# A change to a kernel

A Trainium2 kernel in Tile for eight cores. Each change is traced through the code before it is run; then its result is given, and at the end why.

## The inputs

From the reference program:

~~~python
D_MODEL = 1024
BATCH = 1
SEQ = 256
DEPTH = 2
N_ATTN = (DEPTH + 1) // 2
N_LRU = DEPTH // 2
N_DENSE = (DEPTH + 1) // 2
N_MOE = DEPTH // 2
N_HEADS = 8
HEAD_DIM = D_MODEL // N_HEADS // 2
V_DIM = 2 * HEAD_DIM
Q_BLOCK = 128
SCALE = HEAD_DIM ** -0.5
NEG_INF = -1e30
NUM_BUCKETS = 32
MAX_EXACT = NUM_BUCKETS // 2
MAX_DISTANCE = 128
D_RNN = 1280
N_LRU_BLOCKS = 10
LRU_BLOCK = D_RNN // N_LRU_BLOCKS
CONV_WIDTH = 4
LRU_C = 8.0
D_FF = 2816
N_EXPERTS = 8
TOP_K = 2
D_FF_EXPERT = 3584
NORM_EPS = 1e-6
SUBLN_EPS = 1e-5
kernel_name = "hybrid_diffattn_rglru_moe"
~~~

The reference program's inputs, by name, type and shape, before any split over the cores:

~~~text
x: bfloat16 [1, 256, 1024]
norm_mix: bfloat16 [2, 1024]
norm_ffn: bfloat16 [2, 1024]
norm_final: bfloat16 [1024]
rel_bias: bfloat16 [32, 8]
attn_w_qkv: bfloat16 [1, 1024, 3072]
attn_w_o: bfloat16 [1, 1024, 1024]
attn_lambda_q1: bfloat16 [1, 64]
attn_lambda_k1: bfloat16 [1, 64]
attn_lambda_q2: bfloat16 [1, 64]
attn_lambda_k2: bfloat16 [1, 64]
attn_subln: bfloat16 [1, 128]
lru_w_in: bfloat16 [1, 1024, 2560]
lru_conv_w: bfloat16 [1, 4, 1280]
lru_conv_b: bfloat16 [1, 1280]
lru_gate_a_w: bfloat16 [1, 10, 128, 128]
lru_gate_a_b: bfloat16 [1, 1280]
lru_gate_x_w: bfloat16 [1, 10, 128, 128]
lru_gate_x_b: bfloat16 [1, 1280]
lru_lambda: bfloat16 [1, 1280]
lru_w_out: bfloat16 [1, 1280, 1024]
ffn_w_gate: bfloat16 [1, 1024, 2816]
ffn_w_up: bfloat16 [1, 1024, 2816]
ffn_w_down: bfloat16 [1, 2816, 1024]
moe_router: bfloat16 [1, 1024, 8]
moe_w_gate: bfloat16 [1, 8, 1024, 3584]
moe_w_up: bfloat16 [1, 8, 1024, 3584]
moe_w_down: bfloat16 [1, 8, 3584, 1024]
~~~

## The kernel

This version passes the check below. Parts that the changes do not touch are left out, as marked.

~~~python
import math
import ml_dtypes
import numpy as np
import concourse.bass as bass
from concourse import mybir
f32 = mybir.dt.float32
f16 = mybir.dt.float16
bf = mybir.dt.bfloat16
i32 = mybir.dt.int32
u32 = mybir.dt.uint32
AF = mybir.ActivationFunctionType
ALU = mybir.AluOpType
AX = mybir.AxisListType
ET = mybir.EngineType
ALL = [list(range(8))]
DEPTH = 3
W8 = ("core_a", "core_b", "hbm")
PAIR = ("core_a", "core_b")
AG = "R p f -> S p R f"
def input_shard_spec():
    return {
        "rel_bias": (None, W8),
# ... lines 23 to 34 left out
def _bucket_onehot():
    m = np.arange(384)
    n = 255 - m
    nn = np.maximum(n, 0)
    nf = np.maximum(nn, 1).astype(np.float32)
    large = 16 + (np.log(nf / np.float32(16)) / np.float32(math.log(8.0)) * np.float32(16)).astype(np.int32)
    large = np.minimum(large, 31)
    b = np.where(n < 0, 32, np.where(nn < 16, nn, large))
    oh = np.zeros((33, 384), ml_dtypes.bfloat16)
    oh[b, m] = 1.0
    return oh
def _gather(tc, pairs):
    with tc.collective(replica_groups=ALL, shared_outs=[e for e, _ in pairs], sems=len(pairs)) as cc:
        sems = cc.sems
        incs = [cc.remote_dma_broadcast_einops(e, m, remote_sem=s, repeat=AG) for (e, m), s in zip(pairs, sems)]
        for (e, _), s, i in zip(pairs, sems, incs):
            cc.wait_inc(s, i, acquire=[e])
class _Exchanges:
    def __init__(self, tc, outs):
        self.cm = tc.collective(replica_groups=ALL, shared_outs=outs, sems=len(outs))
        self.cc = self.cm.__enter__()
        self.sems = list(self.cc.sems)
    def send(self, pairs, **pattern):
        now = [(e, m, self.sems.pop(0)) for e, m in pairs]
        incs = [self.cc.remote_dma_broadcast_einops(e, m, remote_sem=s, **pattern) for e, m, s in now]
        for (e, _, s), i in zip(now, incs):
            self.cc.wait_inc(s, i, acquire=[e])
    def gather(self, pairs):
        self.send(pairs, repeat=AG)
    def alltoall(self, pairs):
        self.send(pairs, rearrange="R p S f -> S p R f")
    def close(self):
        self.cm.__exit__(None, None, None)
def _alltoall(tc, pairs):
    with tc.collective(replica_groups=ALL, shared_outs=[e for e, _ in pairs], sems=len(pairs)) as cc:
        sems = cc.sems
        incs = [cc.remote_dma_broadcast_einops(e, m, remote_sem=s, rearrange="R p S f -> S p R f") for (e, m), s in zip(pairs, sems)]
        for (e, _), s, i in zip(pairs, sems, incs):
            cc.wait_inc(s, i, acquire=[e])
def kernel(tc, ins, outs, tap=None):
    with tc.manual_schedule(engines={ET.PE, ET.Activation, ET.DVE, ET.SP, ET.Pool}):
        _body(tc, ins, outs, tap)
def _body(tc, ins, outs, tap):
    nc = tc.nc
    S, V, A, T, G = nc.sync, nc.vector, nc.scalar, nc.tensor, nc.gpsimd
    out = outs[0]
    def stt(o, i0, sc, i1, op0, op1, **k):
        return V.scalar_tensor_tensor(out=o, in0=i0, scalar=sc, in1=i1, op0=op0, op1=op1, **k)
    def dump(pool, ap, n):
        ob = pool.tile([128, n], bf, name="ob")
        V.tensor_copy(ob[:], ap)
        S.dma_start(out=out[0:128, 0:n], in_=ob[:])
    NT = [4 if l % 2 == 0 else 3 for l in range(8)]
    wgm, wum, wdm = {}, {}, {}
    DEP = mybir.DependencyInfo(mybir.DependencyClass.Sync, mybir.DependencyReason.DATA)
    issued = []
    def bulk(o, i, gate=None):
        d = S.dma_start(out=o, in_=i)
        if gate is not None:
            tc.add_manual_dep(d.ins, gate.ins.name, DEP, reason="behind an exchange")
        if len(issued) >= DEPTH:
            tc.add_manual_dep(d.ins, issued[-DEPTH].ins.name, DEP, reason="shallow queue")
        issued.append(d)
    pending = []
    def pump(n, gate=None):
        for j in range(min(n, len(pending))):
            bulk(*pending.pop(0), gate=gate if j < DEPTH else None)
    def load_expert(pool, l):
        e = par_s + l if l % 2 == 0 else l - par_s
        st = par_s * 3 if l % 2 == 0 else par_s * 4
        n = NT[l] * 128
        g = 0 if l == 7 else l
        wgm[l] = pool.tile([128, 8, n], bf, name="wgm%d" % l, tag="wgm%d" % g)
        wum[l] = pool.tile([128, 8, n], bf, name="wum%d" % l, tag="wum%d" % g)
        wdm[l] = pool.tile([128, NT[l], 1024], bf, name="wdm%d" % l, tag="wdm%d" % g)
        for w, nm in ((wgm, "moe_w_gate"), (wum, "moe_w_up")):
            src = ins[nm][0, bass.ds(e, 1), :, bass.ds(st * 128, n)].rearrange("e (k p) f -> p (e k) f", p=128)
            for q in range(2):
                pending.append((w[l][:, 4 * q:4 * q + 4, :], src[:, 4 * q:4 * q + 4, :]))
        src = ins["moe_w_down"][0, bass.ds(e, 1), bass.ds(st * 128, n), :].rearrange("e (k p) f -> p (e k) f", p=128)
        for q in range(0, NT[l], 2):
            w = min(2, NT[l] - q)
            pending.append((wdm[l][:, q:q + w, :], src[:, q:q + w, :]))
    with tc.sbuf_pool(name="keep", bufs=1) as keep, tc.psum_pool(name="jp", bufs=1) as jp:
        wz = keep.tile([128, 512], bf, name="wz")
        V.memset(wz[:], 0.0)
        jk = jp.tile([128, 512], f32, name="jk")
        def warm(n):
            for _ in range(n):
                T.matmul(jk[:], lhsT=wz[:, 0:128], rhs=wz[:], start=True, stop=True)
        NEARLY = 5
        with tc.sbuf_pool(name="pre", bufs=1) as pre:
            idf = keep.tile([128, 128], f32, name="idf")
            G.memset(idf[:], 1.0)
            G.affine_select(out=idf[:], in_=idf[:], pattern=[[-1, 128]], compare_op=ALU.is_equal, fill=0.0, base=0, channel_multiplier=1)
            rbv = pre.tile([33, 1], bf, name="rbv")
            V.memset(rbv[32:33, :], -1e30)
            onef = keep.tile([128, 128], f32, name="onef")
            V.memset(onef[:], 1.0)
            oneb = keep.tile([128, 128], bf, name="oneb")
            V.memset(oneb[:], 1.0)
            n05 = keep.tile([128, 2], f32, name="n05")
            V.memset(n05[:], -0.5)
            idb = keep.tile([128, 128], bf, name="idb")
            V.tensor_copy(idb[:], idf[:])
            idh = keep.tile([128, 128], f16, name="idh")
            V.tensor_copy(idh[:], idf[:])
            io = keep.tile([128, 512], f16, name="io")
            G.iota(io[:], pattern=[[1, 512]], base=0, channel_multiplier=0, allow_small_or_imprecise_dtypes=True)
            iof = keep.tile([128, 8], f32, name="iof")
            G.iota(iof[:], pattern=[[1, 8]], base=0, channel_multiplier=0, allow_small_or_imprecise_dtypes=True)
            tri = keep.tile([128, 128], bf, name="tri")
# ... lines 147 to 149 left out
            oh = pre.tile([33, 384], bf, name="oh")
            x_sb = keep.tile([128, 2, 1024], bf, name="x_sb", tag="x3all")
            rows0 = pre.tile([8, 128], bf, name="rows0")
# ... lines 153 to 163 left out
            wqkv = pre.tile([128, 8, 3, 128], bf, name="wqkv")
# ... lines 165 to 167 left out
            rows = pre.tile([20, 128], bf, name="rows")
            lam4 = pre.tile([1, 4, 64], bf, name="lam4")
# ... lines 170 to 174 left out
            cols0 = pre.tile([128, 8], f32, name="cols0")
            cols = keep.tile([128, 20], f32, name="cols")
            x1T = pre.tile([128, 256], f32, name="x1T")
            x2T = pre.tile([128, 256], f32, name="x2T")
            oT_all = pre.tile([128, 8, 256], f16, name="oT_all", tag="xa")
            xall_f = pre.tile([128, 8, 256], f16, name="xall_f", tag="xb")
            sall_f = pre.tile([128, 8, 2], f32, name="sall_f")
            sall_l = pre.tile([128, 8, 2], f32, name="sall_l")
            dgc = pre.tile([128, 2, 4, 128], f16, name="dgc")
            xpad = pre.tile([128, 2, 260], f16, name="xpad")
            norm_at = {}
            def finish_norm(pool, sall, tag):
                s2 = pool.tile([128, 2], f32, name="s2_" + tag)
                norm_at[tag] = V.tensor_reduce(out=s2[:], in_=sall.rearrange("p r h -> p h r"), axis=AX.X, op=ALU.add)
                V.tensor_scalar(out=s2[:], in0=s2[:], scalar1=1.0 / 1024, scalar2=1e-6, op0=ALU.mult, op1=ALU.add)
                r = pool.tile([128, 2], f32, name="r_" + tag)
                G.tensor_tensor(out=r[:], in0=s2[:], in1=n05[:], op=ALU.pow)
                return r
            def spread(pool, ps, r, tag):
                d = pool.tile([128, 2, 128], f32, name="d_" + tag)
                for h in range(2):
                    V.tensor_scalar_mul(d[:, h, :], idf[:], r[:, h:h + 1])
                for h in range(2):
                    T.matmul(ps[:, h * 128:(h + 1) * 128], lhsT=onef[:], rhs=d[:, h, :], start=True, stop=True)
            tl = keep.tile([128, 2], f32, name="tl")
            def preload(func):
                A.activation(tl[:, 0:1], onef[:, 0:1], func)
            def sumsq(pool, ps, xT, tag):
                sq = pool.tile([128, 256], bf, name="sq_" + tag)
                A.activation(sq[:], xT, AF.Square)
                for h in range(2):
                    T.matmul(ps[:, h:h + 1], lhsT=sq[:, h * 128:h * 128 + 128], rhs=oneb[:, 0:1], start=True, stop=True)
                st = pool.tile([128, 2], f32, name="st_" + tag)
                norm_at["st_" + tag] = V.tensor_copy(st[:], ps[:, 0:2])
                return st
            with tc.psum_pool(name="ps0", bufs=1) as ps0, tc.sbuf_pool(name="at", bufs=1) as at:
                warm(5)
                gp = ps0.tile([1, 384], f32, name="gp", tag="m")
                T.matmul(gp[:], lhsT=rbv[:], rhs=oh[:], start=True, stop=True)
                gb = at.tile([1, 384], bf, name="gb")
                V.tensor_copy(gb[:], gp[:])
                bias = at.tile([128, 384], bf, name="bias")
# ... lines 217 to 220 left out
                par_t = keep.tile([128, 1], f32, name="par_t")
                par = par_t[:]
                wo = pre.tile([128, 8, 128], bf, name="wo")
                bulk(wo[:], ins["attn_w_o"][0].rearrange("(k p) f -> p k f", p=128))
                wgu = [keep.tile([128, 8, 384], bf, name="wgu%d" % j, tag=("wgm5", "wum5")[j]) for j in range(2)]
# ... lines 226 to 228 left out
                wd = keep.tile([128, 3, 1024], bf, name="wd", tag="wdm5")
                bulk(wd[:, 0:2, :], ins["ffn_w_down"][0, 0:256, :].rearrange("(t p) f -> p t f", p=128))
                bulk(wd[0:96, 2, :], ins["ffn_w_down"][0, 256:352, :])
                win = pre.tile([128, 8, 4, 128], bf, name="win")
# ... lines 233 to 235 left out
                gxw = pre.tile([128, 2, 2, 128], bf, name="gxw")
                bulk(gxw[:, :, 0, :], ins["lru_gate_a_w"][0, bass.ds(blk0, 2)].rearrange("b p f -> p b f"))
                bulk(gxw[:, :, 1, :], ins["lru_gate_x_w"][0, bass.ds(blk0, 2)].rearrange("b p f -> p b f"))
                wout = pre.tile([128, 10, 128], bf, name="wout")
                bulk(wout[:], ins["lru_w_out"][0].rearrange("(k p) f -> p k f", p=128))
                gf1 = keep.tile([128, 128], bf, name="gf1")
                S.dma_start(out=gf1[:], in_=ins["norm_ffn"][1:2, :].to_broadcast([128, 128]))
                gfo = keep.tile([128, 128], bf, name="gfo")
                S.dma_start(out=gfo[:], in_=ins["norm_final"][:].unsqueeze(0).to_broadcast([128, 128]))
                S.dma_start(out=par, in_=pti[bass.ds(par_s, 1), :].to_broadcast([128, 1]))
                rt = pre.tile([128, 8], bf, name="rt")
# ... lines 247 to 249 left out
                ss = at.tile([128, 2], f32, name="ss")
                junk = at.tile([128, 2, 1024], bf, name="junk")
                pc = ps0.tile([128, 8], bf, name="pc", tag="m")
# ... lines 253 to 256 left out
                xT_ps = [ps0.tile([128, 4, 256], bf, name="xT_ps%d" % i) for i in range(2)]
                xgT = at.tile([128, 8, 256], f16, name="xgT")
# ... lines 259 to 262 left out
                t0 = at.tile([128, 2], f32, name="t0")
                V.tensor_scalar(out=t0[:], in0=ss[:], scalar1=1.0 / 1024, scalar2=1e-6, op0=ALU.mult, op1=ALU.add)
                r0 = at.tile([128, 2], f32, name="r0")
# ... lines 266 to 275 left out
                q_ps = [ps0.tile([128, 256], f32, name="q_ps%d" % t) for t in range(2)]
                qT = at.tile([128, 2, 256], f16, name="qT")
                for k in range(8):
                    T.matmul(q_ps[0][:], lhsT=wqkv[:, k, 0, :], rhs=xgT[:, k, :], start=k == 0, stop=k == 7)
                rB = ps0.tile([128, 256], f32, name="rB", tag="xT_ps0")
                spread(at, rB, r0, "a")
                lp = at.tile([1, 2, 64], f32, name="lp")
                V.tensor_tensor(out=lp[:], in0=lam4[:, 0::2, :], in1=lam4[:, 1::2, :], op=ALU.mult)
                ls = at.tile([1, 2], f32, name="ls")
                V.tensor_reduce(out=ls[:], in_=lp[:], axis=AX.X, op=ALU.add)
                le = at.tile([1, 2], f32, name="le")
                A.activation(le[:], ls[:], AF.Exp)
                rBs = at.tile([128, 256], f32, name="rBs")
# ... lines 289 to 293 left out
                v_ps = ps0.tile([128, 2, 128], f32, name="v_ps", tag="xT_ps1")
                v = at.tile([128, 2, 128], f16, name="v")
                for k in range(8):
                    T.matmul(v_ps[:, 0, :], lhsT=xgT[:, k, 0:128], rhs=wqkv[:, k, 2, :], start=k == 0, stop=k == 7)
                RNG = [(0, 128), (128, 384)]
                sc = ps0.tile([128, 2, 512], f32, name="sc")
# ... lines 300 to 306 left out
                nl = at.tile([1, 1], f32, name="nl")
                stt(nl[:], le[:, 1:2], -0.2, le[:, 0:1], ALU.add, ALU.subtract)
                nl_ps = ps0.tile([128, 1], f32, name="nl_ps", tag="m")
                T.matmul(nl_ps[:], lhsT=onef[0:1, :], rhs=nl[:], start=True, stop=True)
                nlb = at.tile([128, 1], f32, name="nlb")
                for k in range(8):
                    T.matmul(v_ps[:, 1, :], lhsT=xgT[:, k, 128:256], rhs=wqkv[:, k, 2, :], start=k == 0, stop=k == 7)
                mx = [at.tile([128, 2], f32, name="mx%d" % i) for i in range(2)]
                sm = [at.tile([128, 2], f32, name="sm%d" % i) for i in range(2)]
                p_sb = [at.tile([128, 2, hi - lo], f16, name="p_sb%d" % lo) for lo, hi in RNG]
                oT = at.tile([128, 256], f16, name="oT")
# ... lines 318 to 325 left out
                pc1 = ps0.tile([128, 20], bf, name="pc1", tag="m")
# ... lines 327 to 329 left out
                BL = [[0], [0, 1]]
                a_sb = [at.tile([128, 128 * (1 + q)], f16, name="a_sb%d" % q) for q in range(2)]
                aT = [at.tile([128, 1 + q, 128], f16, name="aT%d" % q) for q in range(2)]
                on = [at.tile([128, 128], f16, name="on%d" % q) for q in range(2)]
                oj = [at.tile([128, 128], f32, name="oj%d" % q) for q in range(2)]
                tmp = [{nm: at.tile([128, 1], f32, name="t_%s%d" % (nm, q)) for nm in ("rs", "cf", "e0", "so", "to", "ro")} for q in range(2)]
                warm(2)
                def mix(q):
                    s0, t_ = sm[q][:, 0:1], tmp[q]
                    V.reciprocal(t_["rs"][:], sm[q][:, 1:2])
                    stt(t_["cf"][:], s0, nlb[:], t_["rs"][:], ALU.mult, ALU.mult)
                    stt(a_sb[q][:], p_sb[q][:, 1, :], t_["cf"][:], p_sb[q][:, 0, :], ALU.mult, ALU.add)
                    stt(t_["e0"][:], s0, 1e-5 / 0.64, s0, ALU.mult, ALU.mult)
                    for b_ in BL[q]:
                        T.transpose(aT_ps[q][:, b_, :], a_sb[q][:, b_ * 128:b_ * 128 + 128], idh[:])
                def weigh(q):
                    V.tensor_copy(aT[q][:], aT_ps[q][:])
                    for b_ in BL[q]:
                        T.matmul(o_ps[q][:], lhsT=aT[q][:, b_, :], rhs=v[:, b_, :], start=b_ == 0, stop=b_ == q)
                    A.activation(oj[q][:], o_ps[q][:], AF.Square, accum_out=tmp[q]["so"][:])
                def root(q):
                    stt(tmp[q]["to"][:], tmp[q]["so"][:], 1.0 / 128 / 0.64, tmp[q]["e0"][:], ALU.mult, ALU.add)
                    G.tensor_tensor(out=tmp[q]["ro"][:], in0=tmp[q]["to"][:], in1=n05[:, 0:1], op=ALU.pow)
                def scaled(q):
                    V.tensor_scalar_mul(on[q][:], o_ps[q][:], tmp[q]["ro"][:])
                    T.transpose(oT_ps[q][:], on[q][:], idh[:])
                def put(q):
                    return V.tensor_scalar_mul(oT[:, q * 128:q * 128 + 128], oT_ps[q][:], cols[:, 3:4])
                V.tensor_copy(cols[:], pc1[:])
                aT_ps = [ps0.tile([128, 1 + q, 128], f16, name="aT_ps%d" % q, tag=("q_ps0", "m")[q]) for q in range(2)]
                o_ps = [ps0.tile([128, 128], f32, name="o_ps%d" % q, tag=("q_ps1", "xT_ps1")[q]) for q in range(2)]
                mix(0)
                weigh(0)
                oT_ps = [ps0.tile([128, 128], f16, name="oT_ps%d" % q, tag=("xT_ps0", "q_ps0")[q]) for q in range(2)]
# ... lines 364 to 375 left out
                xo_ps = ps0.tile([128, 256], bf, name="xo_ps", tag="m")
# ... lines 377 to 379 left out
                xoT = at.tile([128, 256], f32, name="xoT")
                V.tensor_copy(xoT[:], xo_ps[:])
                xoTg = at.tile([128, 256], f32, name="xoTg")
                V.tensor_scalar_mul(xoTg[:], xoT[:], cols[:, 1:2])
                spl = pre.tile([128, 2], f32, name="spl")
                t2 = pre.tile([128, 2], f32, name="t2")
# ... lines 386 to 393 left out
                hb = pre.tile([128, 4], f32, name="hb")
                V.tensor_scalar_mul(hb[:], cols[:, 4:8], 0.5)
                rtg = pre.tile([128, 16], f32, name="rtg")
                x1_ps = ps0.tile([128, 256], f32, name="x1_ps", tag="xT_ps0")
                for k in range(8):
                    T.matmul(x1_ps[:], lhsT=wo[:, k, :], rhs=oT_all[:, k, :], start=k == 0, stop=k == 7)
                xg1 = pre.tile([128, 256], f16, name="xg1")
# ... lines 401 to 404 left out
                sp_ps = ps0.tile([128, 2], f32, name="sp_ps", tag="m")
# ... lines 406 to 411 left out
                sp4 = pre.tile([128, 2], f32, name="sp4")
                nsp4 = pre.tile([128, 2], f32, name="nsp4")
                V.tensor_scalar_mul(sp4[:], spl[:], 4.0)
                V.tensor_scalar_mul(nsp4[:], spl[:], -4.0)
                x1Tg = pre.tile([128, 256], f32, name="x1Tg")
                V.tensor_scalar_mul(x1Tg[:], x1T[:], cols[:, 0:1])
            with tc.psum_pool(name="ps1", bufs=1, reuse_waits="tile") as ps1, tc.sbuf_pool(name="ff", bufs=1, reuse_waits="tile") as ff:
                rf = ps1.tile([128, 256], f32, name="rf")
                rfs = ff.tile([128, 256], f32, name="rfs")
                dn = [ps1.tile([128, 2, 256], f32, name="dn%d" % i) for i in range(4)]
                aT_f = ff.tile([128, 3, 256], f16, name="aT_f")
                dT = ff.tile([128, 8, 256], f16, name="dT")
                HW = [128, 128, 96]
                gu_f = {}
                def up_f(t):
                    w = HW[t]
                    if t == 2:
                        gu_f[t] = [ps1.tile([128, 256], f32, name="gu_f2%d" % j, tag=("rf", "gu_f0")[j])[:] for j in range(2)]
                    else:
                        gu = ps1.tile([128, 2, 256], f32, name="gu_f%d" % t, tag="gu_f%d" % t)
                        gu_f[t] = [gu[:, j, :] for j in range(2)]
                    for j in range(2):
                        for k in range(8):
                            T.matmul(gu_f[t][j][0:w], lhsT=wgu[j][:, k, t * 128:t * 128 + w], rhs=xall_f[:, k, :], start=k == 0, stop=k == 7)
                def act_f(t):
                    w = HW[t]
                    tg, tu, sg = [ff.tile([128, 256], f32, name="%s%d" % (nm, t)) for nm in ("tg", "tu", "sgf")]
                    V.tensor_tensor(out=tg[0:w], in0=gu_f[t][0][0:w], in1=rfs[0:w], op=ALU.mult)
                    A.activation(sg[0:w], tg[0:w], AF.Silu)
                    V.tensor_tensor(out=tu[0:w], in0=gu_f[t][1][0:w], in1=rfs[0:w], op=ALU.mult)
                    V.tensor_tensor(out=aT_f[0:w, t, :], in0=tu[0:w], in1=sg[0:w], op=ALU.mult)
                def down_f(t):
                    w = HW[t]
                    for k in range(8):
                        T.matmul(dn[k // 2][:, k % 2, :], lhsT=wd[0:w, t, k * 128:k * 128 + 128], rhs=aT_f[0:w, t, :], start=t == 0 and k % 2 == 0, stop=t == 2 and k % 2 == 1)
                r1 = finish_norm(ff, sall_f[:], "f")
                up_f(0)
# ... lines 449 to 458 left out
                for i in range(4):
                    dT_at = (A.copy if i % 2 else V.tensor_copy)(dT[:, 2 * i:2 * i + 2, :], dn[i][:])
                dall = pre.tile([128, 8, 256], f16, name="dall", tag="xc")
                xall_l = pre.tile([128, 8, 256], f16, name="xall_l", tag="xa")
                ex = _Exchanges(tc, [dall[:], xall_l[:], sall_l[:]])
                ex.alltoall([(dall[:], dT[:])])
                pump(2, dT_at)
                warm(13)
                V.tensor_scalar_mul(rtg[:, 0:8], rt[:], cols[:, 2:3])
                for j in range(2):
                    V.tensor_copy(rtg[:, 8 + j:16:2], rtg[:, 1 - j:8:2])
                x2_ps = ps1.tile([128, 256], f32, name="x2_ps", tag="gu_f0")
                for k in range(8):
                    T.matmul(x2_ps[:], lhsT=idh[:], rhs=dall[:, k, :], start=k == 0, stop=k == 7)
                xg2 = pre.tile([128, 256], f16, name="xg2")
# ... lines 474 to 477 left out
                sp2_ps = ps1.tile([128, 2], f32, name="sp2_ps", tag="gu_f1")
                st2 = sumsq(pre, sp2_ps, x2T[:], "l")
                pump(10, norm_at["st_l"])
                preload(AF.Exp)
                ex.gather([(xall_l[:], xg2[:]), (sall_l[:], st2[:])])
                ex.close()
                x2o_ps = ps1.tile([128, 2, 128], f32, name="x2o_ps", tag="rf")
                for h in range(2):
                    T.transpose(x2o_ps[:, h, :], x2T[:, h * 128:h * 128 + 128], idf[:])
                x2o = keep.tile([128, 2, 128], f32, name="x2o")
                V.tensor_copy(x2o[:], x2o_ps[:])
                warm(9)
            with tc.psum_pool(name="ps2", bufs=1, reuse_waits="tile") as ps2, tc.sbuf_pool(name="lr", bufs=1, reuse_waits="tile") as lr:
                def t22(nm, dt=f32):
                    return lr.tile([128, 2, 256], dt, name=nm)
                y, xc = t22("y", f16), t22("xc", f16)
                ta, ti, av, a2, tz, hs, gg, g2 = [t22(n) for n in ("ta", "ti", "av", "a2", "tz", "hs", "gg", "g2")]
                yall = [pre.tile([128, 8, 256], f16, name="yall%d" % b, tag=("xb", "xc")[b]) for b in range(2)]
                rb = ps2.tile([128, 256], f32, name="rb")
                rbs = lr.tile([128, 256], f32, name="rbs")
                xb_ps = [ps2.tile([128, 256], f32, name="xb_ps%d" % i) for i in range(2)]
                gt_ps = [ps2.tile([128, 256], f32, name="gt_ps%d" % i) for i in range(2)]
                cv_ps = [ps2.tile([128, 256], f32, name="cv_ps%d" % i) for i in range(2)]
                r2 = finish_norm(lr, sall_l[:], "l")
                load_expert(keep, 5)
                def proj(ps, j, ks):
                    for k in ks:
                        T.matmul(ps[:], lhsT=win[:, k, j, :], rhs=xall_l[:, k, :], start=k == 0, stop=k == 7)
                def pad(b_):
                    V.tensor_tensor(out=xpad[:, b_, 3:259], in0=xb_ps[b_][:], in1=rbs[:], op=ALU.mult)
                def conv(b_):
                    for j in range(4):
                        T.matmul(cv_ps[b_][:], lhsT=dgc[:, b_, j, :], rhs=xpad[:, b_, j:j + 256], start=j == 0, stop=j == 3)
                    A.activation(xc[:, b_, :], cv_ps[b_][:], AF.Identity, bias=cols[:, 10 + b_:11 + b_])
                gx_ps = [[None, None], [None, None]]
                def gates(b_):
                    for j in range(2):
                        gx_ps[b_][j] = ps2.tile([128, 256], f32, name="gx%d%d" % (b_, j), tag="%s_ps%d" % (("xb", "cv")[j], b_))
                        T.matmul(gx_ps[b_][j][:], lhsT=gxw[:, b_, j, :], rhs=xc[:, b_, :], start=True, stop=True)
# ... lines 517 to 524 left out
                def rec(b_):
                    A.activation(ta[:, b_, :], gx_ps[b_][0][:], AF.Tanh, scale=0.5, bias=hb[:, b_:b_ + 1])
                    A.activation(av[:, b_, :], ta[:, b_, :], AF.Exp, scale=nsp4[:, b_:b_ + 1], bias=nsp4[:, b_:b_ + 1])
# ... lines 528 to 540 left out
                def a_part(b_):
                    V.tensor_tensor(out=a2[:, b_, :], in0=av[:, b_, :], in1=av[:, b_, :], op=ALU.mult)
                    stt(tz[:, b_, :], a2[:, b_, :], 1.0, tz[:, b_, :], ALU.add, ALU.mult)
                def g_part(b_):
                    V.tensor_tensor(out=gg[:, b_, :], in0=gt_ps[b_][:], in1=rbs[:], op=ALU.mult)
                    V.tensor_tensor(out=g2[:, b_, :], in0=gg[:, b_, :], in1=gg[:, b_, :], op=ALU.mult)
                    stt(g2[:, b_, :], g2[:, b_, :], 1.0 / 0.044715, gg[:, b_, :], ALU.add, ALU.mult)
                    A.activation(g2[:, b_, :], g2[:, b_, :], AF.Tanh, scale=0.044715 * math.sqrt(2.0 / math.pi))
# ... lines 549 to 565 left out
                x3all = keep.tile([128, 8, 256], f16, name="x3all", tag="x3all")
                st3all = keep.tile([128, 8, 34], f32, name="st3all")
                ex = _Exchanges(tc, [yall[0][:], yall[1][:], st3all[:], x3all[:]])
                ex.gather([(yall[b_][:], y[:, b_, :]) for b_ in range(2)])
                pump(3, y_at)
                warm(26)
                x3T_ps = ps2.tile([128, 256], f32, name="x3T_ps", tag="xb_ps0")
                x3_ps = ps2.tile([128, 2, 128], f32, name="x3_ps", tag="cv_ps0")
                for b_ in range(2):
                    for R in range(5):
                        T.matmul(x3T_ps[:], lhsT=wout[:, 2 * R + b_, :], rhs=yall[b_][:, R, :], start=b_ + R == 0, stop=b_ == 1 and R == 4)
                    for h in range(2):
                        for R in range(5):
                            T.matmul(x3_ps[:, h, :], lhsT=yall[b_][:, R, h * 128:h * 128 + 128], rhs=wout[:, 2 * R + b_, :],
                                     start=b_ + h + R == 0, stop=b_ + h == 2 and R == 4)
                x3T = lr.tile([128, 256], f32, name="x3T")
                V.tensor_tensor(out=x3T[:], in0=x3T_ps[:], in1=x2T[:], op=ALU.add)
                sq3 = lr.tile([128, 256], bf, name="sq3")
                A.activation(sq3[:], x3T[:], AF.Square)
                preload(AF.Silu)
                lg_ps = ps2.tile([128, 2, 17], f32, name="lg_ps", tag="xb_ps1")
                for h in range(2):
# ... lines 588 to 590 left out
                st3 = lr.tile([128, 34], f32, name="st3")
                V.tensor_copy(st3[:], lg_ps[:].rearrange("p a f -> p (a f)"))
                x3o = keep.tile([128, 2, 128], f32, name="x3o")
# ... lines 594 to 596 left out
                x3g = keep.tile([128, 256], f16, name="x3g")
                x3g_at = V.tensor_tensor(out=x3g[:].rearrange("p (a f) -> p a f", a=2), in0=x3o[:], in1=gf1[:].unsqueeze(1).to_broadcast([128, 2, 128]), op=ALU.mult)
                ex.gather([(st3all[:], st3[:]), (x3all[:], x3g[:])])
                ex.close()
                warm(8)
        with tc.sbuf_pool(name="mo", bufs=1, reuse_waits="tile") as mo, tc.psum_pool(name="ps3", bufs=1, reuse_waits="tile") as ps3:
            sgs = [mo.tile([128, 256], bf, name="sg%d" % i) for i in range(2)]
            ybs = [mo.tile([128, 8, 256], f16, name="yb%d" % i) for i in range(2)]
            gus = [ps3.tile([128, 2, 256], f32, name="gu%d" % i) for i in range(3)]
            for z in gus:
                A.copy(z[:], wz[:].rearrange("p (a f) -> p a f", a=2))
            for z in sgs:
                V.memset(z[:], 0.0)
# ... lines 610 to 613 left out
            lg = mo.tile([128, 2, 8], f32, name="lg")
            V.tensor_reduce(out=lg[:], in_=sv[:, :, bass.ds(par_s * 8, 8), :], axis=AX.X, op=ALU.add)
            rr = mo.tile([128, 2], f32, name="rr")
            V.tensor_reduce(out=rr[:], in_=sv[:, :, 16, :], axis=AX.X, op=ALU.add)
# ... lines 618 to 621 left out
            m8 = mo.tile([128, 2, 8], f32, name="m8")
            i8 = mo.tile([128, 2, 8], u32, name="i8")
            oh2 = mo.tile([128, 2, 2, 8], f32, name="oh2")
            M = mo.tile([128, 2, 8], bf, name="M")
# ... lines 626 to 629 left out
            i8f = mo.tile([128, 2, 2], f32, name="i8f")
# ... lines 631 to 634 left out
            pos_ps = ps3.tile([128, 3, 8], f32, name="pos_ps", tag="dp0")
# ... lines 636 to 639 left out
            T.matmul(pos_ps[:, 2, :], lhsT=oneb[:], rhs=M[:, 1, :], start=False, stop=True)
            warm(4)
            rM = mo.tile([128, 2, 8], f32, name="rM")
            V.tensor_tensor(out=rM[:], in0=M[:], in1=rr[:].unsqueeze(2).to_broadcast([128, 2, 8]), op=ALU.mult)
            pos = mo.tile([128, 3, 8], f32, name="pos")
            V.tensor_copy(pos[:], pos_ps[:])
            cnt = pos[:, 2, :]
            regi = mo.tile([1, 16], i32, name="regi")
            V.tensor_scalar_max(regi[:, 0:8], cnt[0:1], 1.0)
            P = [mo.tile([128, 2, 256], bf, name="P%d" % l, tag="P%d" % (l % 2)) for l in range(8)]
            def build_p(l):
                for h in range(2):
                    V.tensor_scalar(out=P[l][:, h, :], in0=io[:, 0:256], scalar1=pos[:, h, l:l + 1], scalar2=rM[:, h, l:l + 1], op0=ALU.is_equal, op1=ALU.mult)
                    yield
            for _ in build_p(0):
                pass
            pairc = mo.tile([128, 4], f32, name="pairc")
            base = mo.tile([128, 4], f32, name="base")
# ... lines 658 to 661 left out
            off = mo.tile([128, 2, 8], f32, name="off")
# ... lines 663 to 669 left out
            Y = mo.tile([128, 8, 768], f16, name="Y")
            xg = [mo.tile([128, 8, 256], bf, name="xgm%d" % l, tag="xgm%d" % (l % 2)) for l in range(8)]
            ac = [mo.tile([128, 4, 256], bf, name="ac%d" % l, tag="ac%d" % (l % 2)) for l in range(8)]
            sT = [T.shape_register(i) for i in range(4)]
            sA = [A.shape_register(i) for i in range(6)]
            def load(eng, i, lo, hi):
                return nc.s_assert_within(eng.value_load(regi[0:1, i:i + 1]), lo, hi, skip_runtime_bounds_check_because="counts of 256 tokens, at least 1, and their sums below 512")
            def set_t(l):
                n = load(T, l, 1, 256)
                T.move_shape([sT[l % 4]], [[(1, n)]])
            def set_a(l):
                n = load(A, l, 1, 256)
                A.move_shape([sA[l % 3]], [[(1, n)]])
                A.move_shape([sA[3 + l % 3]], [[(1, n), (256, 2)]])
            def gather(l, kp):
                s = sT[l % 4]
                gp = ps3.tile([128, 2, 256], f32, name="gp%d_%d" % (l, kp), tag=("ga0", "ga1", "dp0", "dp1")[kp if l == 0 else kp % 2])
                for j in range(2):
                    k = 2 * kp + j
                    for h in range(2):
                        T.matmul(gp[:, j, :].shape_from_register(s), lhsT=x3all[:, k, h * 128:h * 128 + 128],
                                 rhs=P[l][:, h, :].shape_from_register(s), start=h == 0, stop=h == 1)
                sa = sA[3 + l % 3]
                A.activation(xg[l][:, 2 * kp:2 * kp + 2, :].shape_from_register(sa), gp[:].shape_from_register(sa), AF.Copy)
            ctr = [0]
            def up(l, t):
                s = sT[l % 4]
                gu = gus[ctr[0] % 3]
                sg_ = sgs[ctr[0] % 2]
                ctr[0] += 1
                for j, w in enumerate((wgm[l], wum[l])):
                    for k in range(8):
                        T.matmul(gu[:, j, :].shape_from_register(s), lhsT=w[:, k, t * 128:t * 128 + 128],
                                 rhs=xg[l][:, k, :].shape_from_register(s), start=k == 0, stop=k == 7)
                A.activation(sg_[:].shape_from_register(sA[l % 3]), gu[:, 0, :].shape_from_register(sA[l % 3]), AF.Silu)
                V.tensor_tensor(out=ac[l][:, t, :], in0=sg_[:], in1=gu[:, 1, :], op=ALU.mult)
            def down(l, kps):
                s = sT[l % 4]
                yb = ybs[l % 2]
                for kp in kps:
                    dp = ps3.tile([128, 2, 256], f32, name="dp%d_%d" % (l, kp), tag="dp%d" % (kp % 2))
                    for j in range(2):
                        k = 2 * kp + j
                        for t in range(NT[l]):
                            T.matmul(dp[:, j, :].shape_from_register(s), lhsT=wdm[l][:, t, k * 128:k * 128 + 128],
                                     rhs=ac[l][:, t, :].shape_from_register(s), start=t == 0, stop=t == NT[l] - 1)
                    sa = sA[3 + l % 3]
                    A.activation(yb[:, 2 * kp:2 * kp + 2, :].shape_from_register(sa), dp[:].shape_from_register(sa), AF.Copy)
                if 3 not in kps:
                    return
                if l < 6:
                    G.tensor_copy(Y[:, :, bass.ds(load(G, 8 + l, 0, 512), 256)], yb[:])
                else:
                    V.tensor_copy(Y[:, :, bass.ds(vo6[0], 256)], yb[:])
            vo6, vo7 = [], []
            def down_last():
                l, s = 7, sT[7 % 4]
                dps = [gus[(ctr[0] + kp) % 3] for kp in range(4)]
                def part(kp, ts):
                    for j in range(2):
                        k = 2 * kp + j
                        for t in ts:
                            T.matmul(dps[kp][:, j, :].shape_from_register(s), lhsT=wdm[l][:, t, k * 128:k * 128 + 128],
                                     rhs=ac[l][:, t, :].shape_from_register(s), start=j + t == 0, stop=j == 1 and t == NT[l] - 1)
                for kp in range(2):
                    part(kp, range(NT[l] - 1))
                for kp in range(4):
                    part(kp, range(NT[l] - 1 if kp < 2 else 0, NT[l]))
                    dp = dps[kp]
                    if kp % 2:
                        A.activation(Y[:, 2 * kp:2 * kp + 2, bass.ds(vo7[1], 256)], dp[:], AF.Copy)
                    else:
                        V.tensor_copy(Y[:, 2 * kp:2 * kp + 2, bass.ds(vo7[0], 256)], dp[:])
            gt = mo.tile([128, 2, 2], f32, name="gt")
            sl = mo.tile([128, 2, 2, 2], f32, name="sl")
            def slots():
                dv = mo.tile([128, 2], f32, name="dv")
                V.tensor_tensor(out=dv[:], in0=m8[:, :, 0], in1=m8[:, :, 1], op=ALU.subtract)
                yield
                V.tensor_tensor(out=dv[:], in0=dv[:], in1=rr[:], op=ALU.mult)
                yield
                A.activation(dv[:], dv[:], AF.Tanh, scale=0.5)
                yield
                V.tensor_scalar(out=gt[:, :, 0], in0=dv[:], scalar1=0.5, scalar2=0.5, op0=ALU.mult, op1=ALU.add)
                yield
                V.tensor_scalar(out=gt[:, :, 1], in0=dv[:], scalar1=-0.5, scalar2=0.5, op0=ALU.mult, op1=ALU.add)
                yield
                slo = mo.tile([128, 2, 2, 2], f32, name="slo")
                for o in range(2):
                    slot = mo.tile([128, 2, 8], f32, name="slot%d" % o)
                    ohs = mo.tile([128, 2, 2, 8], f32, name="ohs%d" % o)
                    V.tensor_tensor(out=slot[:], in0=pos[:, 0:2, :], in1=off[:, o, :].unsqueeze(1).to_broadcast([128, 2, 8]), op=ALU.add)
                    yield
                    V.tensor_tensor(out=ohs[:], in0=oh2[:], in1=slot[:].unsqueeze(2).to_broadcast([128, 2, 2, 8]), op=ALU.mult)
                    yield
                    V.tensor_reduce(out=slo[:, o], in_=ohs[:], axis=AX.X, op=ALU.add)
                    yield
                sd = mo.tile([128, 2, 2], f32, name="sd")
                V.tensor_tensor(out=sd[:], in0=slo[:, 1], in1=slo[:, 0], op=ALU.subtract)
                yield
                stt(sl[:, 0], sd[:], par, slo[:, 0], ALU.mult, ALU.add)
                yield
                stt(sd[:], sd[:], par, slo[:, 1], ALU.mult, ALU.subtract)
                yield
                V.tensor_scalar_mul(sl[:, 1], sd[:], -1.0)
                yield
            Gma = keep.tile([128, 2, 4, 256], f16, name="Gma")
            pgas = [keep.tile([128, 2, 512], f16, name="pga%d" % o, tag=("wum1", "wdm1")[o]) for o in range(2)]
            def combine_matrix(o):
                pga = pgas[o]
                for h in range(2):
                    pg2 = mo.tile([128, 512], f16, name="pg2%d%d" % (o, h), tag="pg2")
                    V.tensor_scalar(out=pga[:, h, :], in0=io[:], scalar1=sl[:, o, h, 0:1], scalar2=gt[:, h, 0:1], op0=ALU.is_equal, op1=ALU.mult)
                    yield
                    V.tensor_scalar(out=pg2[:], in0=io[:], scalar1=sl[:, o, h, 1:2], scalar2=gt[:, h, 1:2], op0=ALU.is_equal, op1=ALU.mult)
                    yield
                    V.tensor_tensor(out=pga[:, h, :], in0=pga[:, h, :], in1=pg2[:], op=ALU.add)
                    yield
            def combine_transposed(o):
                pga = pgas[o]
                Gp = ps3.tile([128, 4, 256], f16, name="Gp%d" % o, tag="dp%d" % o)
                for q in range(4):
                    for h in range(2):
                        T.transpose(Gp[:, q, h * 128:h * 128 + 128], pga[:, h, q * 128:q * 128 + 128], idh[:])
                for q in range(4):
                    (A.copy if q % 2 else V.tensor_copy)(Gma[:, o, q], Gp[:, q])
            def all_background():
                def some_slots():
                    for i, _ in enumerate(slots()):
                        if i < 3 or i % 3 == 2:
                            yield
                def matrices():
                    for o in range(2):
                        yield from combine_matrix(o)
# ... lines 804 to 809 left out
            background = all_background()
            def step(n):
                for _ in range(n):
                    next(background, None)
            set_t(0)
            set_a(0)
            for kp in range(4):
                gather(0, kp)
            set_t(1)
            set_t(2)
            set_a(1)
            for l in range(8):
                more = l < 7
                up(l, 0)
                step(1)
                if more:
                    gather(l + 1, 0)
                if l == 7:
                    vo6.append(load(V, 14, 0, 512))
                    vo7.append(load(V, 15, 0, 512))
                    vo7.append(load(A, 15, 0, 512))
                if l:
                    down(l - 1, [0] if more else [0, 1])
                up(l, 1)
                step(1)
                if l:
                    down(l - 1, [1, 2] if more else [2, 3])
                if more:
                    gather(l + 1, 1)
                if NT[l] == 4:
                    up(l, 2)
                    step(2)
                if more:
                    gather(l + 1, 2)
                    if l:
                        down(l - 1, [3])
                    gather(l + 1, 3)
                if l < 5:
                    set_t(l + 3)
                up(l, NT[l] - 1)
                step(more)
                if l < 6:
                    set_a(l + 2)
            down_last()
            yr = [keep.tile([128, 8, 256], f16, name="yr%d" % i, tag=("wgm2", "wum2")[i]) for i in range(2)]
            _alltoall(tc, [(yr[i][:], Y[:, :, i * 256:i * 256 + 256]) for i in range(2)])
            step(99)
            warm(3)
            combine_transposed(0)
            warm(6)
            combine_transposed(1)
            warm(7)
            Yt = keep.tile([128, 2, 4, 128], f16, name="Yt", tag="wgm3")
            x4o = mo.tile([128, 2, 128], f32, name="x4o")
            pay = mo.tile([128, 2, 128], bf, name="pay")
            payf = mo.tile([128, 2], f32, name="payf")
            sj = mo.tile([128, 2, 128], f32, name="sj")
            xp = [ps3.tile([128, 128], f32, name="xp%d" % h, tag="gu%d" % h) for h in range(2)]
            def turn(i, o):
                yp = ps3.tile([128, 2, 128], f32, name="yp%d%d" % (i, o), tag=("ga0", "ga1", "dp0", "dp1")[2 * i + o])
                for q in range(2):
                    for k in range(4):
                        T.matmul(yp[:, q, :], lhsT=yr[i][:, 2 * k + o, q * 128:q * 128 + 128], rhs=idh[:], start=k == 0, stop=k == 3)
                (A.copy if o else V.tensor_copy)(Yt[:, o, 2 * i:2 * i + 2, :], yp[:])
            def merge(i, os):
                for h in range(2):
                    for o in os:
                        for q in (2 * i, 2 * i + 1):
                            T.matmul(xp[h][:], lhsT=Gma[:, o, q, h * 128:h * 128 + 128], rhs=Yt[:, o, q, :], start=o + q == 0, stop=o == 1 and q == 3)
            turn(0, 0)
            turn(0, 1)
            turn(1, 0)
            merge(0, (0, 1))
            turn(1, 1)
            merge(1, (0,))
            merge(1, (1,))
            for h in range(2):
                V.tensor_tensor(out=x4o[:, h, :], in0=xp[h][:], in1=x3o[:, h, :], op=ALU.add)
# ... lines 888 to 892 left out
            pfall = mo.tile([128, 8, 2], f32, name="pfall")
            pall = keep.tile([128, 8, 256], bf, name="pall", tag="wdm2")
            _gather(tc, [(pfall[:], payf[:]), (pall[:], pay[:].rearrange("p a f -> p (a f)"))])
            pv = pall[:].rearrange("p r (a f) -> p a r f", a=2)
            fs = mo.tile([128, 2], f32, name="fs")
            V.tensor_reduce(out=fs[:], in_=pfall[:].rearrange("p r a -> p a r"), axis=AX.X, op=ALU.add)
            V.tensor_scalar(out=fs[:], in0=fs[:], scalar1=1.0 / 1024, scalar2=1e-6, op0=ALU.mult, op1=ALU.add)
            fr = mo.tile([128, 2], f32, name="fr")
            G.tensor_tensor(out=fr[:], in0=fs[:], in1=n05[:], op=ALU.pow)
            ob = keep.tile([128, 2, 1024], bf, name="ob", tag="wgm1")
# ... lines 903 to 906 left out
~~~

## The check

Each version is built for the chip and then run in the instruction-level simulator with its race detector on. The run must end, and the outputs must be finite and agree with the reference within bounds. A version can fail by a data race, a semaphore race, a deadlock, NaN or inf, wrong values, a read of memory that it has not written, or a refusal by the build. The simulator fills memory that was never written with NaN and refuses most reads of bytes that still belong to an earlier tile. Tile gives a tile its slot at its first write; tiles of one tag take their slots in the order in which the code first writes them, while other ready work may be reordered; a deadlock over slots is found when the kernel is built.

## Change 1, to the kernel above

~~~diff
--- before.py
+++ after.py
@@ -601,11 +601,12 @@
                 warm(8)
         with tc.sbuf_pool(name="mo", bufs=1, reuse_waits="tile") as mo, tc.psum_pool(name="ps3", bufs=1, reuse_waits="tile") as ps3:
             sgs = [mo.tile([128, 256], bf, name="sg%d" % i) for i in range(2)]
+            sg7 = sgs + [mo.tile([128, 256], bf, name="sg2")]
             ybs = [mo.tile([128, 8, 256], f16, name="yb%d" % i) for i in range(2)]
             gus = [ps3.tile([128, 2, 256], f32, name="gu%d" % i) for i in range(3)]
             for z in gus:
                 A.copy(z[:], wz[:].rearrange("p (a f) -> p a f", a=2))
-            for z in sgs:
+            for z in sg7:
                 V.memset(z[:], 0.0)
             load_expert(mo, 6)
             load_expert(keep, 7)
@@ -703,6 +704,37 @@
                                  rhs=xg[l][:, k, :].shape_from_register(s), start=k == 0, stop=k == 7)
                 A.activation(sg_[:].shape_from_register(sA[l % 3]), gu[:, 0, :].shape_from_register(sA[l % 3]), AF.Silu)
                 V.tensor_tensor(out=ac[l][:, t, :], in0=sg_[:], in1=gu[:, 1, :], op=ALU.mult)
+            def last():
+                l, s, n = 7, sT[7 % 4], NT[7]
+                bank = [gus[(ctr[0] + t) % 3] for t in range(n)]
+                for j, w in enumerate((wgm[l], wum[l])):
+                    for q in range(2):
+                        for t in range(n):
+                            for k in range(4 * q, 4 * q + 4):
+                                T.matmul(bank[t][:, j, :].shape_from_register(s), lhsT=w[:, k, t * 128:t * 128 + 128],
+                                         rhs=xg[l][:, k, :].shape_from_register(s), start=k == 0, stop=k == 7)
+                    if j == 0:
+                        dps = bank + [ps3.tile([128, 2, 256], f32, name="dp7_3", tag="dp0")]
+                        A.copy(dps[3][:], wz[:].rearrange("p (a f) -> p a f", a=2))
+                        for t in range(n):
+                            A.activation(sg7[t][:].shape_from_register(sA[l % 3]), bank[t][:, 0, :].shape_from_register(sA[l % 3]), AF.Silu)
+                            step(1)
+                for t in range(n):
+                    V.tensor_tensor(out=ac[l][:, t, :], in0=sg7[t][:], in1=bank[t][:, 1, :], op=ALU.mult)
+                def part(kp, ts):
+                    for j in range(2):
+                        k = 2 * kp + j
+                        for t in ts:
+                            T.matmul(dps[kp][:, j, :].shape_from_register(s), lhsT=wdm[l][:, t, k * 128:k * 128 + 128],
+                                     rhs=ac[l][:, t, :].shape_from_register(s), start=j + t == 0, stop=j == 1 and t == n - 1)
+                for kp in range(4):
+                    part(kp, range(n - 1))
+                for kp in range(4):
+                    part(kp, range(n - 1, n))
+                    if kp % 2:
+                        A.activation(Y[:, 2 * kp:2 * kp + 2, bass.ds(vo7[1], 256)], dps[kp][:], AF.Copy)
+                    else:
+                        V.tensor_copy(Y[:, 2 * kp:2 * kp + 2, bass.ds(vo7[0], 256)], dps[kp][:])
             def down(l, kps):
                 s = sT[l % 4]
                 yb = ybs[l % 2]
@@ -722,24 +754,6 @@
                 else:
                     V.tensor_copy(Y[:, :, bass.ds(vo6[0], 256)], yb[:])
             vo6, vo7 = [], []
-            def down_last():
-                l, s = 7, sT[7 % 4]
-                dps = [gus[(ctr[0] + kp) % 3] for kp in range(4)]
-                def part(kp, ts):
-                    for j in range(2):
-                        k = 2 * kp + j
-                        for t in ts:
-                            T.matmul(dps[kp][:, j, :].shape_from_register(s), lhsT=wdm[l][:, t, k * 128:k * 128 + 128],
-                                     rhs=ac[l][:, t, :].shape_from_register(s), start=j + t == 0, stop=j == 1 and t == NT[l] - 1)
-                for kp in range(2):
-                    part(kp, range(NT[l] - 1))
-                for kp in range(4):
-                    part(kp, range(NT[l] - 1 if kp < 2 else 0, NT[l]))
-                    dp = dps[kp]
-                    if kp % 2:
-                        A.activation(Y[:, 2 * kp:2 * kp + 2, bass.ds(vo7[1], 256)], dp[:], AF.Copy)
-                    else:
-                        V.tensor_copy(Y[:, 2 * kp:2 * kp + 2, bass.ds(vo7[0], 256)], dp[:])
             gt = mo.tile([128, 2, 2], f32, name="gt")
             sl = mo.tile([128, 2, 2, 2], f32, name="sl")
             def slots():
@@ -818,47 +832,42 @@
             set_t(1)
             set_t(2)
             set_a(1)
-            for l in range(8):
-                more = l < 7
+            for l in range(7):
                 up(l, 0)
                 step(1)
-                if more:
-                    gather(l + 1, 0)
-                if l == 7:
-                    vo6.append(load(V, 14, 0, 512))
-                    vo7.append(load(V, 15, 0, 512))
-                    vo7.append(load(A, 15, 0, 512))
+                gather(l + 1, 0)
                 if l:
-                    down(l - 1, [0] if more else [0, 1])
+                    down(l - 1, [0])
                 up(l, 1)
                 step(1)
                 if l:
-                    down(l - 1, [1, 2] if more else [2, 3])
-                if more:
-                    gather(l + 1, 1)
+                    down(l - 1, [1, 2])
+                gather(l + 1, 1)
                 if NT[l] == 4:
                     up(l, 2)
                     step(2)
-                if more:
-                    gather(l + 1, 2)
-                    if l:
-                        down(l - 1, [3])
-                    gather(l + 1, 3)
+                gather(l + 1, 2)
+                if l:
+                    down(l - 1, [3])
+                gather(l + 1, 3)
                 if l < 5:
                     set_t(l + 3)
                 up(l, NT[l] - 1)
-                step(more)
+                step(1)
                 if l < 6:
                     set_a(l + 2)
-            down_last()
+            vo6.append(load(V, 14, 0, 512))
+            vo7.append(load(V, 15, 0, 512))
+            vo7.append(load(A, 15, 0, 512))
+            down(6, range(4))
+            last()
             yr = [keep.tile([128, 8, 256], f16, name="yr%d" % i, tag=("wgm2", "wum2")[i]) for i in range(2)]
             _alltoall(tc, [(yr[i][:], Y[:, :, i * 256:i * 256 + 256]) for i in range(2)])
             step(99)
-            warm(3)
             combine_transposed(0)
-            warm(6)
+            warm(4)
             combine_transposed(1)
-            warm(7)
+            warm(4)
             Yt = keep.tile([128, 2, 4, 128], f16, name="Yt", tag="wgm3")
             x4o = mo.tile([128, 2, 128], f32, name="x4o")
             pay = mo.tile([128, 2, 128], bf, name="pay")
@@ -878,8 +887,9 @@
                             T.matmul(xp[h][:], lhsT=Gma[:, o, q, h * 128:h * 128 + 128], rhs=Yt[:, o, q, :], start=o + q == 0, stop=o == 1 and q == 3)
             turn(0, 0)
             turn(0, 1)
+            warm(1)
+            merge(0, (0, 1))
             turn(1, 0)
-            merge(0, (0, 1))
             turn(1, 1)
             merge(1, (0,))
             merge(1, (1,))
~~~

### Trace

1. Hunks in order.
 - (a) `sg7 = sgs + [mo.tile([128, 256], bf, name="sg2")]` adds one SBUF tile, 512 bytes per partition, and the memset loop now covers it.
 - (b) `last()` does expert 7's up, gate and down over the three `gus` banks plus `dp7_3` on tag `dp0`. It uses `sT[3]`, `sA[1]`, `sg7`, `ac[7]`, `wgm/wum/wdm[7]` and `Y`.
 - (c) `down_last` is removed.
 - (d) The main loop runs l = 0..6; the `vo6`/`vo7` loads, `down(6, range(4))` and `last()` follow it.
 - (e) `warm` counts change on bank `jk`.
 - (f) `merge(0, (0, 1))` moves before `turn(1, 0)`.

2. Does the extra 512 bytes fit? About 208 KiB is usable. The unprinted call sites of `load_expert` for 0 to 4 are taken as `keep`, since the later reuse of tags `wgm1`, `wgm2`, `wgm3`, `wum1` and `wdm2` is in `keep`.
 - Experts 0 to 5: 3 × 24576 + 3 × 18432 = 129024.
 - The other printed `keep` tiles, rounded up to 32 bytes: `wz` 1024, `idf` 512, `onef` 512, `oneb` 256, `idb` 256, `idh` 256, `io` 1024, `tri` 256, `x3all` 4096, `gf1` and `gfo` 512, `x2o` 1024, `st3all` 1088, `x3o` 1024, `x3g` 512, `Gma` 4096, and small ones 224. That is 16672, so `keep` is 145696.
 - `mo`: expert 6 24576, `sgs` 1024, `ybs` 8192, `P` 2048, `Y` 12288, `xg` 8192, `ac` 4096, `pg2` 1024, `x4o` 1024, `pay` 512, `sj` 1024, and small tiles of about 1472. That is 65472; with `sg2` it is 65984.
 The total is 211680, so about 1,200 bytes remain. Left-out lines could hold small tiles, so this is a fit on the printed lines, with little to spare.

3. PSUM banks: `jk`, `gu0..2`, `ga0`, `ga1`, `dp0`, `dp1` make eight. `dp7_3` is [128, 2, 256] f32, 2 KiB, on the existing tag `dp0`, so no bank is added.

4. Slot order on `dp0`: `down(6, range(4))` first writes dp6_0 (dp0), dp6_1 (dp1), dp6_2 (dp0), dp6_3 (dp1). The next on `dp0` is `A.copy(dps[3][:], ...)`, then `Gp0`, then `yp10`. Could the copy wait on something behind it? dp6_2's only reader is the ACT activation inside `down(6)`, ahead of the copy on ACT, and that activation needs only work traced ahead of `last()`. No cycle arises. `Gp0` waits for dp7_3's final `A.activation`, which needs `part(3, ...)`, also earlier.

5. Which banks does `last()` take? `up` runs 4+3+4+3+4+3+4 = 25 times, so `ctr[0] % 3` is 1 and `bank` is gus[1], gus[2], gus[0]: three distinct tiles for n = 3. The last `up` used gus[0] (24 % 3); its ACT and DVE reads are traced earlier, so the later matmul is ordered after them.

6. Accumulation bits for j = 0. Trips: q = 0 gives bank 0 k = 0..3, bank 1 k = 0..3, bank 2 k = 0..3; q = 1 gives k = 4..7 in the same order. Does one bank's `start` at k = 0 wipe another's partial sum? The Trainium skill (PSUM) confines the clear to the bank written, and each open group has its own bank. Each finishes with k = 7 `stop`.

7. For j = 1, `start` at k = 0 clears the bits of the whole bank, including the gate half. The gate sum is complete and the bytes are kept; nothing adds to columns of j = 0 until `part`. The Silu read of `bank[t][:, 0, :]` is traced before the j = 1 matmuls. Can ACT read while PE writes the same bank? The accesses are to one tile, and Tile serialises same-bank pairs of two engines, so the matmul waits for that Silu.

8. The product: `V.tensor_tensor(out=ac[l][:, t, :], in0=sg7[t][:], in1=bank[t][:, 1, :])` reads all 256 columns although only n were written. sg0 and sg1 were memset and later hold finite values; sg2 holds its memset zeros beyond n. The banks were zeroed by `A.copy(z[:], ...)` and hold finite older up results beyond n. One PSUM input and one SBUF input are legal for DVE. No NaN enters here.

9. The down part. `part(kp, range(2))` for kp = 0..3 runs (j0,t0) with start, (j0,t1), (j1,t0), (j1,t1). The start clears the bank; the j1,t0 write finds clear bits and overwrites; t1 adds. Then `part(kp, range(2, 3))` has t = 2, no start, and adds; stop falls at j = 1, t = 2. Four open groups sit in four distinct banks, gus[1], gus[2], gus[0], dp0.
 bank[0] is overwritten by part(0) only after the DVE read of `bank[0][:, 1, :]`, because all three products are traced before the first `part`. Each sum is therefore k-complete: 3 × 128 rows.

10. Full-width evacuation reads `dps[kp][:]`. For kp 0..2, columns past n are old finite values. For kp = 3 the fresh tile on `dp0` is fully written by `A.copy`, which closes the unwritten-read question. kp 0 and 2 go by V with `vo7[0]`, loaded on V; 1 and 3 by A with `vo7[1]`, loaded on A: the engines match.

11. Order on `Y`: expert 6's copy is on V in `down(6)`, before expert 7's writes, so 7's columns overwrite 6's excess columns, as the offsets require. The ACT writes to `Y` overlap V's write by bytes, and Tile orders them by trace. `3 not in kps` with `range(4)` is False, so the copy happens; `vo6[0]` is appended before `down(6)`.

12. Shape registers. `set_t(7)` is issued at l = 4 into sT[3]; expert 3's last PE use is `down(3, [3])` at l = 4, traced before it. `down(6)` uses sT[2], set for 6 at l = 3. `set_a(7)` is issued at l = 5 into sA[1] and sA[4], after `down(4, [3])`. `gather(7, kp)` at l = 6 uses sA[4], and `last()` uses sA[1]. `down(6)` uses sA[3], set at l = 4 and not reset. All values hold.

13. Loop rewrite: for l = 0, `if l` still skips `down`. For l = 1 and 6, `down(l-1)` covers [0], [1, 2], [3] exactly once. `gather(7, 0..3)` completes at l = 6, so `xg[7]` is whole before `last()`. ac[7] on tag `ac1` follows ac[5], whose reads end in `down(5)` at l = 6.

14. Background: the old total was 4 × 5 + 3 × 3 + 2 = 31 steps; the new is 29 + 3 = 32, and `step(99)` drains the rest before `combine_transposed(0)` reads `pgas`. The generator body is partly left out, but its order of yields is the same. A step inside `last()` puts vector work between Silus; `slots` and `combine_matrix` touch none of the `gus` banks.

15. `merge(0, (0, 1))` reads Yt[:, o, 0..1], written by `turn(0, 0)` and `turn(0, 1)` before it. Gma is written for both o by `combine_transposed`. xp[h] starts at o = q = 0 first, and the stop stays in `merge(1, (1,))`. xp0 and xp1 are on `gu0` and `gu1`, whose last readers are the evacuations of step 10; the turns between write `ga0`, `ga1`, `dp0`, `dp1` only. `warm(1)` writes only `jk`, so no open group is disturbed.

16. The exchange still follows all Y writes, and its tags `wgm2`/`wum2` belong to expert 2, long finished. No semaphore use changes.

17. Weighing: no fault was found in the printed lines. The riskiest new access is the full read of `dps[3]`, closed by `A.copy(dps[3][:], wz...)`. The remaining doubt is the thin SBUF margin of step 2. The forecast is a pass.

Verdict before the run: it passes the check (chance of passing: 88 in 100).

### Result

The version passed the check.

## Why change 1 passed

A near version read memory that it had not written, or went out of bounds:

~~~text
concourse.bass_interp.WorkerFailure: Worker process crashed during simulation: 1 (exit code 1), 2 (exit code 1), 3 (exit code 1), 4 (exit code 1), 5 (exit code 1), 6 (exit code 1), 7 (exit code 1), 8 (exit code 1)
Worker 1 raised RuntimeError: Attempt to read data for psum tensor dp7_3_2236 (id: 112) accessed memory that's potentially conflicting with
- dn2_526 (line 421, id: 25)
- gt_ps0_738 (line 499, id: 37)
~~~

From that version to this one:

~~~diff
--- before.py
+++ after.py
@@ -715,4 +715,6 @@
                                          rhs=xg[l][:, k, :].shape_from_register(s), start=k == 0, stop=k == 7)
                     if j == 0:
+                        dps = bank + [ps3.tile([128, 2, 256], f32, name="dp7_3", tag="dp0")]
+                        A.copy(dps[3][:], wz[:].rearrange("p (a f) -> p a f", a=2))
                         for t in range(n):
                             A.activation(sg7[t][:].shape_from_register(sA[l % 3]), bank[t][:, 0, :].shape_from_register(sA[l % 3]), AF.Silu)
@@ -720,5 +722,4 @@
                 for t in range(n):
                     V.tensor_tensor(out=ac[l][:, t, :], in0=sg7[t][:], in1=bank[t][:, 1, :], op=ALU.mult)
-                dps = bank + [ps3.tile([128, 2, 256], f32, name="dp7_3", tag="dp0")]
                 def part(kp, ts):
                     for j in range(2):
~~~

The place where the change could most easily break is the full-width evacuation of the fourth down bank. `part` writes `dps[kp][:, j, :].shape_from_register(s)`, so only as many columns of each half as the register holds (n here is that token count, not the `n = NT[7]` of `last()`). The final reads take all 256: `A.activation(Y[...], dps[kp][:], AF.Copy)` for kp = 1 and 3, `V.tensor_copy` for 0 and 2.

For kp 0 to 2 the tiles are the `gus`, filled once by `A.copy(z[:], wz[:]...)`, so columns past n hold finite data of the same tile. `dp7_3` is a new tile on tag `dp0`. The line `A.copy(dps[3][:], wz[:].rearrange("p (a f) -> p a f", a=2))` writes all of it before the first matmul of `part(3, ...)`.

The near version created `dp7_3` without that copy. Its message says that a read of `dp7_3` met bytes of `dn2` and `gt_ps0`, tiles of closed PSUM pools. The message does not name the reading instruction, but the kp = 3 activation is the only line of `last()` that reads `dps[3]`, and it reads past column n. That earlier `dp0` tiles left those bytes untouched is also likely, since expert tiles there are written through shape registers.

The deciding rule comes from the check's description and the message: most reads of bytes that still belong to an earlier tile are refused, as the read of `dp7_3` was. In the kernel before the change, `down_last` evacuated the pre-filled `gus` only.

On a chip. No chip run of this version is shown, and a pass in the simulator leaves that open.

The trace in hindsight. The forecast was right. Step 10 decided it: the tile on `dp0` is "fully written by `A.copy`", which is the line the near version lacked.

Recounted: 25 `up` calls, so `ctr[0] % 3` is 1; background steps go from 31 to 32; printed SBUF comes to 145696 + 65984 = 211680, which leaves about 1,200 of about 212,800.

Step 2 took the `load_expert` calls for experts 0 to 4, which are not printed, as `keep`. Step 11 relied on region offsets, and step 14 on `all_background`, both partly left out. The pass settles that the build found space and that the simulator met no fault from these; the exact margin stays open.

To carry over. When work moves from a long-lived, pre-filled PSUM tile to a fresh tile on a reused tag, compare the columns its register-shaped matmuls write with the columns the evacuation reads, and find the full write that covers the difference.
